# A change to a kernel

A Trainium2 kernel in raw Bass. Each change is traced through the code before it is run; then its result is given, and at the end why.

## The inputs

From the reference program:

~~~python
D_MODEL = 2048
BATCH = 1
SEQ = 512
DEPTH = 1
HG_WIDTH = 1024
HG_HEADS = 8
HG_HEAD_DIM = HG_WIDTH // HG_HEADS
HG_CHUNK = 32
RW_WIDTH = 1024
RW_HEAD_DIM = 64
RW_HEADS = RW_WIDTH // RW_HEAD_DIM
RW_DECAY_LORA = 64
RW_AAA_LORA = 64
RW_MV_LORA = 32
RW_GATE_LORA = 160
RW_SHIFT_WIDTH = 3 * RW_WIDTH + RW_DECAY_LORA + RW_AAA_LORA + RW_GATE_LORA
IN_WIDTH = 4 * HG_WIDTH + RW_SHIFT_WIDTH + 2 * D_MODEL
IN_SPLITS = (HG_WIDTH, 2 * HG_WIDTH, 3 * HG_WIDTH, 4 * HG_WIDTH,
             4 * HG_WIDTH + RW_SHIFT_WIDTH, 4 * HG_WIDTH + RW_SHIFT_WIDTH + D_MODEL)
RW_SPLITS = (RW_WIDTH, 2 * RW_WIDTH, 3 * RW_WIDTH, 3 * RW_WIDTH + RW_DECAY_LORA,
             3 * RW_WIDTH + RW_DECAY_LORA + RW_AAA_LORA)
N_GROUPS = 4
EXPERTS_PER_GROUP = 8
N_EXPERTS = N_GROUPS * EXPERTS_PER_GROUP
TOP_K_IN_GROUP = 2
D_EXPERT = 512
DISPATCH_BLOCK = 128
NORM_EPS = 1e-6
RW_GN_EPS = 64e-5
kernel_name = 'hybrid_hgrn2_rwkv7_hier_moe'
~~~

The reference program's inputs, by name, type and shape:

~~~text
x: float32 [1, 512, 2048]
norm_mix_w: float32 [1, 2048]
w_in: float32 [1, 2048, 11552]
hgrn_lb_raw: float32 [1, 1024]
hgrn_onorm_w: float32 [1, 128]
rw_mu: float32 [1, 3360]
rw_w0: float32 [1, 1024]
rw_w_up: float32 [1, 64, 1024]
rw_a0: float32 [1, 1024]
rw_a_up: float32 [1, 64, 1024]
rw_g_up: float32 [1, 160, 1024]
rw_k_k: float32 [1, 1024]
rw_k_a: float32 [1, 1024]
rw_r_k: float32 [1, 16, 64]
rw_ln_w: float32 [1, 1024]
rw_ln_b: float32 [1, 1024]
rw_v0: float32 [0, 1024]
rw_v_down: float32 [0, 1024, 32]
rw_v_up: float32 [0, 32, 1024]
w_branch_hg: float32 [1, 1024, 2048]
w_branch_rw: float32 [1, 1024, 2048]
w_out: float32 [1, 2048, 2048]
norm_ffn_w: float32 [1, 2048]
router_group_w: float32 [1, 2048, 4]
router_group_b: float32 [1, 4]
router_expert_w: float32 [1, 2048, 32]
router_expert_b: float32 [1, 32]
expert_w_gate: float32 [1, 32, 2048, 512]
expert_w_up: float32 [1, 32, 2048, 512]
expert_w_down: float32 [1, 32, 512, 2048]
final_norm_w: float32 [2048]
~~~

## The kernel

This version passes the check below. Parts that the changes do not touch are left out, as marked.

~~~python
from contextlib import ExitStack
import numpy as np
import concourse.bass as bass
from concourse import mybir
ALU = mybir.AluOpType
ACT = mybir.ActivationFunctionType
F32 = mybir.dt.float32
F32R = mybir.dt.float32r
BF16 = mybir.dt.bfloat16
I32 = mybir.dt.int32
U32 = mybir.dt.uint32
AX_X = mybir.AxisListType.X
P = 128
D = 2048
T = 512
KT = D // P
TT = T // P
WIDTH = 1024
HEADS = WIDTH // P
HG_CHUNK = 32
RW_CHUNK = 64
# ... lines 22 to 24 left out
N_GROUPS, PER_GROUP = 4, 8
N_EXPERTS = N_GROUPS * PER_GROUP
D_EXPERT = 512
SLOTS = 64
UP_ROWS, DOWN_ROWS = 8, 2
PAIRS, DOWNS = KT // UP_ROWS, D_EXPERT // (P * DOWN_ROWS)
MAX_BLOCKS = 2 * T // SLOTS + N_EXPERTS
HG_GATES = 2
# ... lines 33 to 35 left out
N_COLUMNS = MAX_BLOCKS + 4
NORM_EPS = 1e-6
GN_EPS = 64e-5
PASSES = 3
CONST = {n: i for i, n in enumerate(
# ... lines 41 to 61 left out
    step = {m: (x >= m) & (x < 2 * m) & (s > t) for m in (1, 2, 4, 8, 16, 32)}
# ... lines 63 to 90 left out
class Order:
    def __init__(self, eng, sem, base=0):
        self.eng, self.sem, self.base, self.n = eng, sem, base, 0
    def done(self, ins):
        self.n += 1
        ins.then_inc(self.sem, 1)
    def wait(self):
        self.eng.wait_ge(self.sem, self.base + self.n)
def wait_apart(eng, passed, sem, value):
    eng.wait_ge(sem, value)
    eng.sem_inc(passed, 1)
# ... lines 102 to 106 left out
    k, which = n // PASSES, n % PASSES
# ... lines 108 to 137 left out
def phase_norm(nc, io, keep):
    with ExitStack() as ctx:
# ... lines 140 to 142 left out
        rows = mem.sb("param_rows", [P, P])
        var, rstd, tmp = mem.sb("x_var", [P, TT]), mem.sb("x_rstd", [P, TT]), mem.sb("x_rstd_tmp", [P, TT])
# ... lines 145 to 147 left out
        x_in = [mem.sem(f"x_in{t}") for t in range(TT)]
# ... lines 149 to 152 left out
        sq_done, ms_ready, act_o, dve_o = mem.sem("sq_done", "ms_ready", "norm_act_o", "norm_dve_o")
# ... lines 154 to 247 left out
        def _(pe):
            ident = keep["const"][:, CONST["ident"], :]
# ... lines 250 to 283 left out
def branch_params(dve, keep):
# ... lines 285 to 287 left out
    e, one, lb, rest = (keep["lb"][:, j, :] for j in range(4))
# ... lines 289 to 302 left out
def phase_hgrn(nc, io, keep, block, sems):
    UNITS = 4 + HG_GATES
# ... lines 305 to 308 left out
    with ExitStack() as ctx:
# ... lines 310 to 331 left out
        dve_o, act_o, const_ready = sems.sem("hg_dve_o", "hg_act_o", "hg_const_ready")
# ... lines 333 to 344 left out
        def columns(i, u):
# ... lines 346 to 382 left out
        def _(act):
# ... lines 384 to 435 left out
            def square(i):
                act.wait_ge(o_done, i + 1)
                act.activation(o_sq[:], o_ps[:], ACT.Square).then_inc(sq_ready, 1)
                act.wait_ge(sq_ready, i + 1)
                act.activation(sq_hi[:], o_sq[:], ACT.Copy).then_inc(sq_split, 1)
# ... lines 441 to 447 left out
            dve.tensor_copy(ones_r[:], keep["const"][:, CONST["ones"], :])
# ... lines 449 to 513 left out
        def _(pe):
            pe.sem_inc(ring["unit_done"], 2)
            ident = keep["const"][:, CONST["ident"], :]
            def head(i, last):
# ... lines 518 to 526 left out
                at = [3 * PASSES * KT]
# ... lines 528 to 592 left out
def phase_rwkv(nc, io, keep, block, sems, early):
    PAIRS = HEADS
# ... lines 595 to 598 left out
    UNITS = 3 + HG_GATES
# ... lines 600 to 607 left out
    with ExitStack() as ctx:
# ... lines 609 to 621 left out
        kbd_r, kbd, step = mem.shared(("rw_kbd_r", [P, 2, T], F32R), ("rw_kbd", [P, QUADS, 4, RW_CHUNK], F32),
                                      ("rw_step", [P, 2, 2, QUADS, RW_CHUNK], F32))
# ... lines 624 to 646 left out
        dve_o, act_o, low_copied, low_ready = sems.sem("rw_dve_o", "rw_act_o", "low_copied", "low_ready")
# ... lines 648 to 668 left out
        keep.update(ring_before=BEFORE, rw_gate_stored=gate_stored, rw_gates=16 * (HG_GATES * (PAIRS - 1) + LAST_UNITS),
                    rw_last_y=last_y, rw_y_stored=y_stored)
# ... lines 671 to 726 left out
        def _(act):
# ... lines 728 to 752 left out
            def pair(p, q, half, last):
# ... lines 754 to 852 left out
        def _(dve):
            const = lambda n, half: keep["const"][:, CONST[n], RW_CHUNK * half:RW_CHUNK * half + RW_CHUNK]
# ... lines 855 to 878 left out
            def pair(p, q, half, last):
# ... lines 880 to 887 left out
                for u in (1, 2):
                    n = FIRST + UNITS * (q - 1) + u
                    dve.wait_ge(z_read[n % 2], TURN + UNITS * half + n // 2 + 2)
# ... lines 891 to 1007 left out
                if last:
                    y_f, y_hi = y_out[:, 0, :].bitcast(F32), keep["y_hi"][:, KT - 1, :]
                    ring_used(dve, ring, BEFORE - 1)
                    dve.wait_ge(y_ready, PAIRS)
                    dve.tensor_copy(y_hi, y_f).then_inc(last_hi, 1)
                    dve.wait_ge(last_hi, 1)
                    tt(keep["y_lo"][:, KT - 1, :], y_f, y_hi.bitcast(F32), ALU.subtract).then_inc(last_y, 1)
# ... lines 1015 to 1017 left out
            dve.scalar_tensor_tensor(center[:], keep["const"][:, CONST["block64"], :], -1.0 / HALF,
                                     keep["const"][:, CONST["ident"], :], ALU.mult, ALU.add)
            dve.tensor_copy(block64_r[:], keep["const"][:, CONST["block64"], :])
# ... lines 1021 to 1031 left out
        def _(pe):
            ident = keep["const"][:, CONST["ident"], :]
# ... lines 1034 to 1044 left out
            def pair(p, q, half, last):
# ... lines 1046 to 1052 left out
                def dense(count):
# ... lines 1054 to 1056 left out
                    for _ in range(own):
                        u, n = at_n[0] // (PASSES * KT), at_n[0] % (PASSES * KT)
                        slot = (q + u) % 2
                        if n == 0:
                            ring_ready(pe, ring, unit0 + u)
                            pe.wait_ge(z_read[slot], TURN + UNITS * half + (FIRST + UNITS * q + u) // 2 + 1)
# ... lines 1063 to 1105 left out
                wait_apart(pe, keep["pe_waits"], tok_by_act, 3 * p + 3)
# ... lines 1107 to 1113 left out
                wait_apart(pe, keep["pe_waits"], xm_ready, 2 * p + 1)
                wait_apart(pe, keep["pe_waits"], mats_ready, 2 * p + 2)
# ... lines 1116 to 1125 left out
                for lv in range(len(LEVELS)):
                    dense(at_level[lv])
                    wait_apart(pe, keep["pe_waits"], ax_t_ready, len(LEVELS) * p + lv + 1)
                    wait_apart(pe, keep["pe_waits"], step_ready, len(LEVELS) * p + lv + 1)
# ... lines 1130 to 1152 left out
                wait_apart(pe, keep["pe_waits"], xm_ready, 2 * p + 2)
# ... lines 1154 to 1166 left out
                wait_apart(pe, keep["pe_waits"], tail_by_act, ACT_TAIL * p + 3)
                wait_apart(pe, keep["pe_waits"], tail_by_dve, DVE_TAIL * p + 3)
# ... lines 1169 to 1184 left out
                wait_apart(pe, keep["pe_waits"], tail_by_act, ACT_TAIL * p + 4)
                wait_apart(pe, keep["pe_waits"], tail_by_dve, DVE_TAIL * p + 4)
# ... lines 1187 to 1191 left out
                wait_apart(pe, keep["pe_waits"], tail_by_dve, DVE_TAIL * p + 6)
                wait_apart(pe, keep["pe_waits"], s_ready, (N_CHUNKS - 1) * (p + 1))
# ... lines 1194 to 1228 left out
def phase_merge(nc, io, keep, block, sems):
# ... lines 1230 to 1234 left out
    with ExitStack() as ctx:
        mem = Memory(nc, ctx)
        m_hi, m_lo = (mem.sb(n, [P, KT, T], F32R) for n in ("merged_hi", "merged_lo"))
        y_hi, y_lo, h, ring, z_in, y_in = (keep[n] for n in ("y_hi", "y_lo", "h", "ring", "z", "mg_y_in"))
# ... lines 1239 to 1244 left out
        parts, sum_ready, sum_hi, sum_lo = sems.sem("mg_parts", "sum_ready", "sum_hi", "sum_lo")
        hn_stored = sems.sem("hn_stored")
        keep["hn_stored"] = hn_stored
        x_in, h_ready, group_done, branches_done, squares = sems.sem(
            "res_x_in", "h_ready", "group_done", "branches_done", "h_squares")
        keep.update(branch_parts=parts, h_squares_done=squares, h_ready=h_ready)
        tile4 = lambda a: a[:].rearrange("p k c -> p (k c)").rearrange("p (a t) -> p a t", t=T)
        half = KT // 2
        one = lambda a, f: a[:, bass.ds(f, 1), :].rearrange("p a t -> p (a t)")
        @block.sync
        def _(sp):
# ... lines 1256 to 1274 left out
            for dst, part in ((y_hi, 1), (y_lo, 0)):
                sp.dma_start(dst[:, 0:half, :].bitcast(F32), rows(0, half, part)).then_inc(y_in[0], 16)
            sp.wait_ge(ring["unit_done"], BEFORE + 2)
            sp.wait_ge(keep["rw_y_stored"], 16 * (HEADS - 1))
            for dst, part in ((y_hi, 1), (y_lo, 0)):
                sp.dma_start(dst[:, half:KT - 1, :].bitcast(F32), rows(half, KT - 1, part)).then_inc(y_in[1], 16)
# ... lines 1281 to 1286 left out
            with sp.Fori(1, half - 1) as j:
                for q in range(2):
                    f = 2 * j + q
                    wait_apart(sp, ring["passed"], parts, f - 1)
                    load_gates(f, q)
                    load_weights(f + 2, merge_slot(q))
            for f in range(KT - 2, KT):
                wait_apart(sp, ring["passed"], parts, f - 1)
# ... lines 1295 to 1304 left out
        def _(pool):
            pool.wait_ge(branches_done, 1)
            for t in range(TT):
                pool.dma_start(h[:, t, :], io["x"][0][t * P:(t + 1) * P, :]).then_inc(x_in, 16)
            rows = io["hn"].rearrange("(t p) d -> p t d", p=P)
            for j in range(N_OUT):
                pool.wait_ge(h_ready, 4 * j + 4)
                pool.dma_start(rows[:, :, NB * j:NB * j + NB], h[:, :, NB * j:NB * j + NB]).then_inc(hn_stored, 16)
        @block.scalar
        def _(act):
# ... lines 1315 to 1318 left out
            with act.Fori(0, half) as j:
                for q in range(2):
# ... lines 1321 to 1323 left out
                    act.activation(one(m_hi, f), merged[:], ACT.Copy).then_inc(sum_hi, 1)
            act.sem_inc(squares, 1)
            for j in range(N_OUT):
# ... lines 1327 to 1329 left out
                for t in range(TT):
                    act.wait_ge(h_ready, 4 * j + t + 1)
                    act.wait_ge(squares, 4 * j + t + 1)
                    act.activation(merged[:], h[:, t, NB * j:NB * j + NB], ACT.Square,
                                   accum_out=keep["h_squares"][:, t, j:j + 1]).then_inc(squares, 1)
        @block.vector
        def _(dve):
            dve.wait_ge(keep["rw_gate_stored"], keep["rw_gates"])
            with dve.Fori(0, half) as j:
                for q in range(2):
# ... lines 1340 to 1343 left out
                    dve.tensor_tensor(part_r[:], z[q][1], gates[q][:, 1, :], ALU.mult).then_inc(parts, 1)
                    dve.wait_ge(parts, f + 1)
# ... lines 1346 to 1348 left out
                    dve.tensor_tensor(one(m_lo, f), merged[:], one(m_hi, f).bitcast(F32), ALU.subtract).then_inc(sum_lo, 1)
            dve.wait_ge(parts, KT)
            dve.sem_inc(branches_done, 1)
            for j in range(N_OUT):
# ... lines 1353 to 1357 left out
                dve.wait_ge(x_in, 16 * TT)
# ... lines 1359 to 1363 left out
        def _(pe):
# ... lines 1365 to 1375 left out
            with pe.Fori(1, half) as j:
                for q in range(2):
                    f = 2 * j + q
                    ring_ready(pe, ring, BEFORE + f)
                    pe.wait_ge(parts, f - 1)
# ... lines 1381 to 1415 left out
    rows = slice(UP_ROWS // 2 * piece, UP_ROWS // 2 * (piece + 1))
# ... lines 1417 to 1421 left out
def route_loads(sp, io, keep):
    pre, router_in = keep["pre"], keep["router_in"]
    sp.wait_ge(keep["branch_parts"], KT)
    for part, key in ((slice(0, N_GROUPS), "router_group"), (slice(N_GROUPS, N_GROUPS + N_EXPERTS), "router_expert")):
        sp.dma_start(pre["w_router"][:, :, part], k_tiles(io[key + "_w"][0])).then_inc(router_in, 16)
        n = part.stop - part.start
        sp.dma_start(pre["bias"][:, part], io[key + "_b"].to_broadcast([P, n])).then_inc(router_in, 16)
    sp.dma_start(pre["places"], io["square_constants"][:, len(CONST), :]).then_inc(router_in, 16)
    sp.dma_start(pre["w_perm"][:].rearrange("p (n j) -> p n j", j=UP_ROWS),
                 io["norm_ffn_w"].rearrange("a (n p j) -> p (a n) j", p=P, j=UP_ROWS)).then_inc(router_in, 16)
def route_consts(dve, keep):
    pre, made = keep["pre"], Order(dve, keep["const_made"], keep["params_made"])
    ramp, ident = keep["const"][:, CONST["ramp"], :], keep["const"][:, CONST["ident"], :]
# ... lines 1435 to 1475 left out
def moe_tiles(mem, keep):
# ... lines 1477 to 1480 left out
    w_gate, w_up = [weight("gate0")], [weight("up0")]
# ... lines 1482 to 1499 left out
    keep.update(w_gate=[[w, w] for w in w_gate], w_up=[[w, w] for w in w_up], w_down=w_down)
    keep["ex_y_hi"], keep["rt_words"] = mem.shared(("ex_y_high", [P, D], F32R), ("rt_words", [P, D], F32))
def phase_route(nc, io, keep, block, mem, sems):
# ... lines 1503 to 1506 left out
    bank = keep["banks"]
# ... lines 1508 to 1520 left out
    wt_table, tok_f = mem.sb("wt_table", [P, N_COLUMNS]), mem.sb("tok_f", [P, N_COLUMNS])
    rs_choice = mem.sb("rt_rs_choice", [P, 2, TT])
    keep["first_tok"] = first_tok
    keep.update(rs_slot=rs_slot, rs_table=rs_table, wt_table=wt_table, tok_f=tok_f)
    first_then_pair = mem.sb("rt_then_ex_w1", [P, 2 * D])
    h_t = [first_then_pair[:, T * s:T * s + T] for s in range(4)]
    second = {"w_gate": first_then_pair[:].rearrange("p (j f) -> p j f", f=D_EXPERT), "w_up": mem.sb("ex_w_up0b", [P, UP_ROWS, D_EXPERT])}
    for key in ("w_gate", "w_up"):
        keep[key][0][1] = second[key]
    var, rstd, tmp = (mem.sb("h_" + n, [P, TT]) for n in ("var", "rstd", "rstd_tmp"))
    lg = mem.sb("logits", [P, TT, NL])
    one = lambda n: mem.sb("rt_" + n, [P, TT, 1])
# ... lines 1533 to 1539 left out
    slot_e, late_e, part = by_expert(0, 0), by_expert(0, 1), by_group_of(0, 2)
# ... lines 1541 to 1548 left out
    iota = keep["const"][:, CONST["ramp"]:CONST["ramp"] + TT, :]
# ... lines 1550 to 1561 left out
    dve_o, turned, h_t_ready, odd_ready, lgt_done, lgt_read, act_done, pe_done = sems.sem(
# ... lines 1563 to 1565 left out
    at = {}
    after = lambda eng, name: eng.wait_ge(dve_o, at[name])
# ... lines 1568 to 1588 left out
        order = Order(dve, dve_o)
        tt, ts, stt = dve.tensor_tensor, dve.tensor_scalar, dve.scalar_tensor_tensor
        def step(ins):
            order.done(ins)
            order.wait()
# ... lines 1594 to 1687 left out
        order = keep["route_order"]
        tt = dve.tensor_tensor
        def step(ins):
            order.done(ins)
            order.wait()
# ... lines 1693 to 1704 left out
        order = keep["route_order"]
        tt, ts, stt = dve.tensor_tensor, dve.tensor_scalar, dve.scalar_tensor_tensor
        def step(ins):
            order.done(ins)
            order.wait()
# ... lines 1710 to 1752 left out
        order = keep["route_order"]
# ... lines 1754 to 1757 left out
    def _(pool):
# ... lines 1759 to 1762 left out
        pool.memset(keep["xg_both"][:], 0.0).then_inc(zero_ready, 1)
        pool.wait_ge(keep["hn_stored"], 16 * TT)
    @block.scalar
    def _(act):
# ... lines 1767 to 1773 left out
        act.activation(tmp[:], rstd[:], ACT.Sqrt).then_inc(act_done, 1)
# ... lines 1775 to 1785 left out
    def _(pe):
        ident, ones = keep["const"][:, CONST["ident"], :], keep["const"][:, CONST["ones"], :]
# ... lines 1788 to 1838 left out
    def tables(pe):
        ident = keep["const"][:, CONST["ident"], :]
# ... lines 1841 to 1845 left out
        pe.matmul(expert_ps, of_expert[:], ident, start=True, stop=True, skip_group_check=True).then_inc(pe_done, 1)
# ... lines 1847 to 1852 left out
def phase_experts(nc, io, keep, block, mem, sems):
    UNITS, PARTS = 2, 4
    w_gate, w_up, w_down, pair_in, down_in = (keep[n] for n in ("w_gate", "w_up", "w_down", "pair_in", "down_in"))
    DC = D_EXPERT // P
    HALF_D = D // 2
    GROUPS = D // D_EXPERT
    SPREAD = TT * GROUPS
    SPREAD_BANKS = (6, 7, 2, 3, 0, 1, 5, 6, 2, 3, 0, 1, 6, 7, 2, 3)
    EARLY_ADDS = 10
    idx = mem.sb("ex_idx", [P, 1], U32)
    w_slot, tok_slot = mem.sb("ex_w_slot", [P, 1]), mem.sb("ex_tok_slot", [P, 1])
    parts = mem.sb("fin_parts", [P, 2, TT])
    var, ms, rstd, root = (mem.sb("fin_" + n, [P, TT + 1]) for n in ("var", "ms", "rstd", "root"))
    h, xg, w_perm, bank = keep["h"], keep["xg"], keep["pre"]["w_perm"], keep["banks"]
    y, y_hi, y_lo = keep["ex_y"], keep["ex_y_hi"], keep["ex_y_lo"]
    x_t = keep["x_t"]
    sig, h_sb = keep["pre"]["lg_t"], keep["pre"]["w_router"][:].rearrange("p k n -> p (k n)")[:, 0:D_EXPERT]
    act_g = sig
    h_t = keep["const"][:, CONST["step8_step16"]:, :].rearrange("p a k -> p (a k)").rearrange("p (c s) -> p c s", s=SLOTS)
    four = lambda a, n: a[:, CONST[n]:CONST[n] + TT, :].rearrange("p a t -> p (a t)")
    to_token, iota = four(keep["const_r"], "ones"), four(keep["const"], "ramp")
    gate_up, down_ps = bank[4], [bank[0], bank[1]]
    x_one = [bank[n][:].rearrange("p (k s) -> p k s", s=SLOTS) for n in (2, 3)]
    x_two = [bank[n][:].rearrange("p (k s) -> p k s", s=P) for n in (2, 3, 6, 7)]
    h_ps = bank[5][:].rearrange("p (k s) -> p k s", s=SLOTS)[:, 0:DC, :]
    by_c = lambda a, c: a[:].rearrange("p (k c f) -> p k c f", k=2, f=D_EXPERT)[:, :, c, :]
# ... lines 1879 to 1888 stand in the diff
    x_turned, x_ready, product_done, sig_ready, gated, h_done, h_turned, h_ready, down_done, y_read = sems.sem(
        "ex_x_turned", "ex_x_ready", "ex_product_done", "ex_sig_ready", "ex_gated", "ex_h_done", "ex_h_turned",
        "ex_h_ready", "ex_down_done", "ex_y_read")
    w_ready, to_token_ready, y_hi_done, y_lo_done, spread_done, added = sems.sem(
        "ex_w_ready", "ex_to_token_ready", "ex_y_hi_done", "ex_y_lo_done", "ex_spread_done", "ex_added")
    w_final_in, squared, ms_ready, root_done, dve_o, finished, stored = sems.sem(
        "fin_w_in", "fin_squared", "fin_ms_ready", "fin_root_done", "fin_dve_o", "fin_finished", "fin_stored")
# ... lines 1896 to 1903 stand in the diff
                scale = w_perm[:, 8 * g:8 * g + 8].rearrange("p (k a) -> p k a", a=1).to_broadcast([P, 8, SLOTS])
                dve.tensor_tensor(x_t[:, 8 * g:8 * g + 8, halves[s]], x_one[g], scale, ALU.mult).then_inc(x_ready, 1)
        def copy_two(turned):
            for g in range(4):
                dve.wait_ge(x_turned, turned + g + 1)
                scale = w_perm[:, 4 * g:4 * g + 4].rearrange("p (k a) -> p k a", a=1).to_broadcast([P, 4, P])
                dve.tensor_tensor(x_t[:, 4 * g:4 * g + 4, :], x_two[g], scale, ALU.mult).then_inc(x_ready, 1)
# ... lines 1911 to 1915 left out
            dve.scalar_tensor_tensor(h_sb[high, :], gate_up[high, :], rs[u][high, :], act_g[high, :], ALU.mult,
                                     ALU.mult).then_inc(h_done, 1)
        def add(o, base):
            t, f = o // GROUPS, D_EXPERT * (o % GROUPS)
            dve.wait_ge(spread_done, base + o + 1)
            part = h[:, t, f:f + D_EXPERT]
            dve.tensor_tensor(part, bank[SPREAD_BANKS[o]][:], part, ALU.add).then_inc(added, 1)
# ... lines 1923 to 1929 stand in the diff
                    add(o, base)
            gate(i, 0)
# ... lines 1932 to 1947 stand in the diff
        copy_one(0, 0)
        keep["route_slot_tables"](dve)
# ... lines 1950 to 1994 stand in the diff
            if n == PAIRS - 1:
                wait_apart(sp, loads_passed, product_done, b)
            else:
                wait_apart(sp, loads_passed, unit_used, UNITS * b + n + 1)
            load_pair(sp, io, keep, e, n, u)
        def late(b, u, e):
            pair(b, u, e, PAIRS - 1)
            downs(b, e)
        def downs(b, e):
            for n in range(DOWNS):
                if n == DOWNS - 1:
                    wait_apart(sp, loads_passed, down_done, 2 * b)
                else:
                    wait_apart(sp, loads_passed, unit_used, UNITS * b + UNITS + PAIRS + n)
                load_down(sp, io, keep, e, n)
        STATIC = N_EXPERTS - 4
        slot = lambda b: slice(b, b + 1)
        for piece, (used, count) in enumerate(((half_used, 1), (unit_used, 2 * UNITS + 1))):
            wait_apart(sp, loads_passed, used, count)
            load_piece(sp, io, keep, slot(2), 0, 0, piece, (half_in[0], pair_in[0][0])[piece])
        for piece, (used, count) in enumerate(((half_used, 2), (product_done, 1))):
            wait_apart(sp, loads_passed, used, count)
            load_piece(sp, io, keep, slot(1), 1, 1, piece, (half_in[1], pair_in[1][0])[piece])
        downs(1, slot(1))
        pair(3, 1, slot(3), 0)
        late(2, 0, slot(2))
        with sp.Fori(2, STATIC - 2, 2) as i:
            for u in range(2):
                pair(i + u + 2, u, bass.ds(i + u + 2, 1), 0)
                late(i + u + 1, 1 - u, bass.ds(i + u + 1, 1))
        pair(STATIC, 0, slot(STATIC), 0)
        late(STATIC - 1, 1, slot(STATIC - 1))
        n_blocks = blocks(sp)
        sp.wait_ge(keep["route_steps"], keep["route_at"]["blocks"])
        def expert(b):
            return bass.ds(sp.value_load(keep["blk_expert"][0:1, bass.ds(b - STATIC, 1)], min_val=0, max_val=N_EXPERTS - 1), 1)
        last = sp.value_load(keep["n_blocks"][:, 1:2], min_val=N_EXPERTS - 2, max_val=MAX_BLOCKS - 2)
        with sp.Fori(STATIC, last, 2) as i:
            e0, e1, e2 = (expert(i + n) for n in range(3))
            pair(i + 1, 1, e1, 0)
            late(i, 0, e0)
            pair(i + 2, 0, e2, 0)
            late(i + 1, 1, e1)
# ... lines 2038 to 2050 stand in the diff
            return pool.indirect_dma_start(into, None, io["hn"], bass.IndirectOffsetOnAxis(ap=rows, axis=0),
                                           bounds_check=T - 1, oob_is_err=False)
        pool.wait_ge(keep["route_steps"], keep["route_at"]["first_tokens"])
        fetch(xg[0], keep["first_tok"][:]).then_inc(first_x_in, 16)
        pool.wait_ge(keep["route_steps"], keep["route_at"]["tokens"])
# ... lines 2056 to 2077 stand in the diff
                for k, part in enumerate(halves):
                    f = HALF_D * k + D_EXPERT * c
                    act.activation(y[halves[u], f:f + D_EXPERT], down_ps[c][part, :], ACT.Copy,
                                   scale=w_slot[part, :]).then_inc(y_read, 1)
                if u == 1:
                    act.wait_ge(y_read, 4 * b + 2 * c + 6)
# ... lines 2084 to 2106 stand in the diff
        idents = (keep["const"][low, CONST["ident"], low], keep["const"][high, CONST["ident"], high])
        n_blocks = blocks(pe)
        pe.sem_inc(unit_used, 2 * UNITS)
        pe.sem_inc(y_read, 4)
        pe.sem_inc(spread_done, SPREAD)
        pe.sem_inc(added, SPREAD)
        pe.sem_inc(y_lo_done, 1)
        def turn_one(s, arrived, landed):
            wait_apart(pe, keep["pe_waits"], arrived, landed)
            for g in range(2):
# ... lines 2117 to 2120 left out
                mm.then_inc(x_turned, 1)
        def turn_two(groups):
            for g in groups:
                for k in range(4):
                    n, j = divmod(4 * g + k, UP_ROWS)
                    rows = keep["xg_both"][:].rearrange("s (d j) -> s d j", j=UP_ROWS)[:, P * n:P * n + P, j]
                    mm = pe.transpose(x_two[g][:, k, :], rows, whole)
                mm.then_inc(x_turned, 1)
        def spread(t, i, groups=range(GROUPS)):
            base = 8 * i
            if t == 0:
                pe.wait_ge(to_token_ready, i)
                pe.wait_ge(y_lo_done, i + 1)
            for g in groups:
                o, f = GROUPS * t + g, D_EXPERT * g
                b = SPREAD_BANKS[o]
                if b in SPREAD_BANKS[:o]:
                    last = max(n for n in range(o) if SPREAD_BANKS[n] == b)
                    wait_apart(pe, keep["pe_waits"], added, base + last + 1)
                rows = to_token[:, P * t:P * t + P]
                pe.matmul(bank[b][:], rows, y_hi[:, f:f + D_EXPERT], start=True, stop=False, skip_group_check=True)
                pe.matmul(bank[b][:], rows, y_lo[:, f:f + D_EXPERT], start=False, stop=True,
                          skip_group_check=True).then_inc(spread_done, 1)
        def gate_up_part(i, u, m, first):
            b, n, second_half = i + u, m // 2, m % 2
            if (m, u) in ((0, 0), (2, 1)):
                if not first or u:
                    pe.wait_ge(half_in[u], 32)
            if not second_half and n == 0:
                wait_apart(pe, keep["pe_waits"], pair_in[n][u], 16 * i + 32)
            elif not second_half:
                wait_apart(pe, keep["pe_waits"], pair_in[n][0], 32 * b + 32)
            for j in range(4 * second_half, 4 * second_half + 4):
# ... lines 2154 to 2157 left out
                mm = pe.matmul(gate_up[high, :], x_t[:, k, halves[u]], w_up[n][u][:, j, :], start=start, stop=stop,
# ... lines 2159 to 2161 left out
            elif second_half:
                mm.then_inc(unit_used, 1)
            elif first and u == 0:
                mm.then_inc(half_used, 1)
        def hidden(b):
            wait_apart(pe, keep["pe_waits"], h_done, b + 1)
            for k in range(DC):
                n, j = divmod(k, DOWN_ROWS)
                columns = h_sb[high, :].rearrange("s (n p j) -> s n j p", p=P, j=DOWN_ROWS)[:, n, j, :]
                mm = pe.transpose(h_ps[:, k, :], columns, idents[1])
            mm.then_inc(h_turned, 1)
        def down(i, u, first):
            b = i + u
            pe.wait_ge(h_ready, b + 1)
            for k in range(DC):
                n, j = divmod(k, DOWN_ROWS)
                if j == 0:
                    wait_apart(pe, keep["pe_waits"], down_in[n], 16 * b + 16)
                for c in range(2):
                    if k == 0:
                        pe.wait_ge(y_read, 4 * b + 2 * c + 2)
                        if u == 0 and not first:
                            last = max(o for o in range(SPREAD) if SPREAD_BANKS[o] == c)
                            wait_apart(pe, keep["pe_waits"], added, 8 * i + last + 1)
                    lo_c, hi_c = D_EXPERT * c, HALF_D + D_EXPERT * c
                    pe.matmul(down_ps[c][low, :], h_t[:, k, :], w_down[n][:, j, lo_c:lo_c + D_EXPERT], start=(k == 0),
                              stop=(k == DC - 1), skip_group_check=True)
                    mm = pe.matmul(down_ps[c][high, :], h_t[:, k, :], w_down[n][:, j, hi_c:hi_c + D_EXPERT],
                                   start=(k == 0), stop=(k == DC - 1), skip_group_check=True)
                    if k == DC - 1:
# ... lines 2192 to 2198 stand in the diff
                if first and m == 1:
                    keep["route_tables"](pe)
                if not first and 0 < m < PARTS - 1:
                    spread(m - 1, i)
            if first:
                keep["route_weights"](pe)
                hidden(i)
            else:
                spread(2, i)
                spread(3, i, (0, 1))
                hidden(i)
                spread(3, i, (2, 3))
            down(i, 0, first)
            if first:
                turn_one(1, x_in, 16)
                pe.wait_ge(x_ready, 4)
            for m in range(PARTS):
# ... lines 2216 to 2245 stand in the diff
        keep["z"].append(tiles.psum("in_z1", [P, T]))
        keep["z_read"] = mem.sem("in_z_read0", "in_z_read1")
        keep["mg_y_in"] = mem.sem("mg_y_in0", "mg_y_in1")
        keep["xn_half_used"] = mem.sem("xn_half_used")
        for n in ("router_in", "router_ready", "const_made", "zero_ready"):
            keep[n] = mem.sem("rt_" + n)
        keep["pair_in"] = [mem.sem("ex_pair_in0a", "ex_pair_in0b"), [mem.sem("ex_pair_in1")] * 2]
# ... lines 2253 to 2272 left out
        keep["n_blocks"], keep["blk_expert"] = moe.sb("n_blocks", [1, 2], I32), moe.sb("blk_expert", [1, MAX_BLOCKS + 2], I32)
        keep["banks"] = [moe.psum(f"bank{b}", [P, T]) for b in range(8)]
        phase_route(nc, io, keep, block, moe, mem)
        phase_experts(nc, io, keep, block, moe, mem)
def build(nc, io):
    with ExitStack() as ctx:
        mem = Memory(nc, ctx)
        keep = {
            "par": mem.sb("par", [P, P]), "one_ka": mem.sb("one_minus_k_a", [P, HEADS]),
            "lb": mem.sb("lb", [P, 4, HEADS]), "weights": mem.sb("weights", [P, 2, TT]),
            "pool_waits": mem.sem("pool_waits_passed"), "pe_waits": mem.sem("pe_waits_passed"),
        }
        io["pool_waits"] = keep["pool_waits"]
# ... lines 2286 to 2304 left out
    io = {n: nc.dram_tensor(f"in_{n}_dram", a.shape, mybir.dt.from_np(a.dtype), kind="ExternalInput").ap()
          for n, a in arrays.items()}
# ... lines 2307 to 2310 left out
        io[n] = nc.dram_tensor(f"scratch_{n}", shape, dt).ap()
# ... lines 2312 to 2321 left out
~~~

## The check

Each version is built for the chip and then run in the instruction-level simulator with its race detector on. The run must end, and the outputs must be finite and agree with the reference within bounds. A version can fail by a data race, a semaphore race, a deadlock, NaN or inf, wrong values, a read of memory that it has not written, or a refusal by the build. The simulator fills memory that was never written with NaN and refuses most reads of bytes that still belong to an earlier tile.

## Change 1, to the kernel above

~~~diff
--- before.py
+++ after.py
@@ -1879,10 +1879,14 @@
     low, high = slice(0, SLOTS), slice(SLOTS, P)
     halves = (low, high)
     rs = keep["rs_slot"]
-    w_final, junk = (w[0][0][:].rearrange("p j f -> p (j f)")[:, 0:D] for w in (w_gate, w_up))
-    LAST_BANKS = (6, 7, 2, 3, 4, 5, 0, 1)
-    pieces = [(t, slice(0, D)) for t in range(TT - 1)] + [
-        (TT - 1, slice(0, D // 2)), (TT - 1, slice(D // 2, 3 * D // 4)), (TT - 1, slice(3 * D // 4, D))]
+    quarter = lambda w, n: w[0][0][:, 4 * n:4 * n + 4, :].rearrange("p j f -> p (j f)")
+    w_final, junk = quarter(w_gate, 0), quarter(w_up, 0)
+    staged = [quarter(w_gate, 1), quarter(w_up, 1)]
+    h_slot = keep["xg_both"]
+    tok_wide = keep["const"][:, CONST["ones"] + 1, :]
+    same_token = keep["const_r"][:, CONST["ones"], :]
+    FINAL_BANKS = (7, 2, 3, 6)
+    h_rows = io["ys"][0:T, :].rearrange("(t p) d -> p t d", p=P)
     unit_used, half_used = sems.sem("ex_unit_used", "ex_half_used")
     half_in = sems.sem("ex_half_in0", "ex_half_in1")
     idx_ready, loads_passed, first_x_in, x_in = sems.sem("ex_idx_ready", "ex_loads_passed", "ex_first_x_in", "ex_x_in")
@@ -1896,8 +1900,11 @@
     def blocks(eng):
         eng.wait_ge(keep["route_steps"], keep["route_at"]["n_blocks"])
         return eng.value_load(keep["n_blocks"][:, 0:1], min_val=N_EXPERTS, max_val=MAX_BLOCKS)
+    def last_pair(eng):
+        return eng.value_load(keep["n_blocks"][:, 1:2], min_val=N_EXPERTS - 2, max_val=MAX_BLOCKS - 2)
     @block.vector
     def _(dve):
+        whole = keep["const"][:, CONST["ident"], :]
         def copy_one(s, turned):
             for g in range(2):
                 dve.wait_ge(x_turned, turned + g + 1)
@@ -1923,7 +1930,21 @@
         def slot_values(b, u):
             dve.tensor_copy(rs[1 - u][:], keep["rs_table"][:, bass.ds(b + 1, 1)])
             dve.tensor_copy(w_slot[:], keep["wt_table"][:, bass.ds(b, 1)]).then_inc(w_ready, 1)
-        def pair(i, first):
+        order = Order(dve, dve_o)
+        def step(ins):
+            order.done(ins)
+            order.wait()
+        def roots(c, seen):
+            dve.tensor_scalar(ms[:, c], var[:, c], 1.0 / D, NORM_EPS, ALU.mult, ALU.add).then_inc(ms_ready, 1)
+            dve.wait_ge(root_done, seen)
+            step(dve.reciprocal(rstd[:, c], root[:, c]))
+            step(dve.tensor_tensor(var[:, c], rstd[:, c], rstd[:, c], ALU.mult))
+            step(dve.tensor_tensor(var[:, c], var[:, c], ms[:, c], ALU.mult))
+            step(dve.tensor_scalar(var[:, c], var[:, c], -0.5, 1.5, ALU.mult, ALU.add))
+            step(dve.tensor_tensor(rstd[:, c], var[:, c], rstd[:, c], ALU.mult))
+        def finish(t):
+            dve.scalar_tensor_tensor(staged[t % 2], h[:, t, :], rstd[:, t:t + 1], w_final, ALU.mult, ALU.mult).then_inc(finished, 1)
+        def pair(i, first, final=False):
             base = 8 * i
             if not first:
                 for o in range(EARLY_ADDS):
@@ -1932,16 +1953,33 @@
             if first:
                 keep["route_weight_table"](dve)
             slot_values(i, 0)
-            dve.tensor_copy(tok_slot[:], keep["tok_f"][:, bass.ds(i, 1)])
+            copied = dve.tensor_copy(tok_slot[:], keep["tok_f"][:, bass.ds(i, 1)])
+            if final:
+                order.done(copied)
             if first:
                 copy_one(1, 2)
             if not first:
                 for o in range(EARLY_ADDS, SPREAD):
                     add(o, base)
+            if final:
+                order.wait()
+                dve.tensor_scalar(tok_wide, whole, 0.0, tok_slot[:], ALU.mult, ALU.add).then_inc(to_token_ready, 2)
+                dve.wait_ge(squared, TT)
+                roots(slice(0, TT), 1)
+                dve.wait_ge(w_final_in, 16)
+                finish(0)
+                finish(1)
             gate(i + 1, 1)
             slot_values(i + 1, 1)
-            dve.tensor_scalar(to_token, iota, tok_slot[:], None, ALU.is_equal).then_inc(to_token_ready, 2)
-            copy_two(2 * i + 4)
+            if final:
+                dve.wait_ge(half_used, 3)
+                dve.tensor_scalar(same_token, bank[6][:, 0:P], tok_slot[:], None, ALU.is_equal).then_inc(to_token_ready, 2)
+                for t in range(2, TT):
+                    dve.wait_ge(stored, 16 * (t - 1))
+                    finish(t)
+            else:
+                dve.tensor_scalar(to_token, iota, tok_slot[:], None, ALU.is_equal).then_inc(to_token_ready, 2)
+                copy_two(2 * i + 4)
             for c in range(2):
                 dve.wait_ge(y_hi_done, i + c + 1)
                 dve.tensor_tensor(by_c(y_lo, c), by_c(y, c), by_c(y_hi, c).bitcast(F32), ALU.subtract).then_inc(y_lo_done, 1)
@@ -1950,45 +1988,22 @@
         keep["route_rest"](dve)
         n_blocks = blocks(dve)
         pair(0, True)
-        with dve.Fori(2, n_blocks, 2) as i:
+        last = last_pair(dve)
+        with dve.Fori(2, last, 2) as i:
             pair(i, False)
-        order = Order(dve, dve_o)
-        def step(ins):
-            order.done(ins)
-            order.wait()
-        def last_add(e, base):
-            c, t, k = e // (2 * TT), e // 2 % TT, e % 2
+        pair(last, False, True)
+        base = 8 * n_blocks
+        dve.wait_ge(first_x_in, 32)
+        for e in range(4):
+            c, k = e // 2, e % 2
             f = HALF_D * k + D_EXPERT * c
             dve.wait_ge(spread_done, base + e + 1)
-            part = h[:, t, f:f + D_EXPERT]
-            dve.tensor_tensor(part, bank[LAST_BANKS[e % 8]][:], part, ALU.add).then_inc(added, 1)
-        def scales(g):
-            c = slice(2 * g, 2 * g + 2)
-            dve.wait_ge(squared, TT + 2 * g + 2)
-            step(dve.tensor_tensor(var[:, c], parts[:, 0, c], parts[:, 1, c], ALU.add))
-            dve.tensor_scalar(ms[:, c], var[:, c], 1.0 / D, NORM_EPS, ALU.mult, ALU.add).then_inc(ms_ready, 1)
-            dve.wait_ge(root_done, g + 1)
-            step(dve.reciprocal(rstd[:, c], root[:, c]))
-            step(dve.tensor_tensor(var[:, c], rstd[:, c], rstd[:, c], ALU.mult))
-            step(dve.tensor_tensor(var[:, c], var[:, c], ms[:, c], ALU.mult))
-            step(dve.tensor_scalar(var[:, c], var[:, c], -0.5, 1.5, ALU.mult, ALU.add))
-            step(dve.tensor_tensor(rstd[:, c], var[:, c], rstd[:, c], ALU.mult))
-        def finish(t):
-            for part in (p for at, p in pieces if at == t):
-                dve.scalar_tensor_tensor(h[:, t, part], h[:, t, part], rstd[:, t:t + 1], w_final[:, part], ALU.mult,
-                                         ALU.mult).then_inc(finished, 1)
-        base = 8 * n_blocks
-        dve.wait_ge(w_final_in, 16)
-        for e in range(SPREAD - 2):
-            last_add(e, base)
-        scales(0)
-        finish(0)
-        for e in range(SPREAD - 2, SPREAD):
-            last_add(e, base)
-        finish(1)
-        scales(1)
-        finish(2)
-        finish(3)
+            part = h_slot[:, f:f + D_EXPERT]
+            dve.tensor_tensor(part, bank[FINAL_BANKS[e]][:], part, ALU.add).then_inc(added, 1)
+        dve.wait_ge(squared, TT + 2)
+        step(dve.tensor_tensor(var[:, TT:TT + 1], parts[:, 0, 0:1], parts[:, 1, 0:1], ALU.add))
+        roots(slice(TT, TT + 1), 2)
+        dve.scalar_tensor_tensor(h_slot[:], h_slot[:], rstd[:, TT:TT + 1], w_final, ALU.mult, ALU.mult).then_inc(finished, 1)
     @block.sync
     def _(sp):
         def pair(b, u, e, n):
@@ -2038,13 +2053,22 @@
         e0, e1 = (expert(last + n) for n in range(2))
         pair(last + 1, 1, e1, 0)
         late(last, 0, e0)
-        late(last + 1, 1, e1)
         wait_apart(sp, loads_passed, unit_used, UNITS * n_blocks + 1)
         sp.dma_start(w_final, io["final_norm_w"].rearrange("(a d) -> a d", a=1).to_broadcast([P, D])).then_inc(w_final_in, 16)
-        for n, (t, part) in enumerate(pieces):
-            sp.wait_ge(finished, n + 1)
-            sp.dma_start(io["out"][0, t * P:(t + 1) * P, part], h[:, t, part]).then_inc(stored, 16)
-        sp.wait_ge(stored, 16 * len(pieces))
+        def store_h(t):
+            wait_apart(sp, loads_passed, added, 8 * last + GROUPS * (t + 1))
+            sp.dma_start(h_rows[:, t, :], h[:, t, :]).then_inc(half_in[0], 16)
+        store_h(0)
+        store_h(1)
+        pair(last + 1, 1, e1, PAIRS - 1)
+        store_h(2)
+        store_h(3)
+        downs(last + 1, e1)
+        for t in range(TT):
+            sp.wait_ge(finished, t + 1)
+            sp.dma_start(io["out"][0, t * P:(t + 1) * P, :], staged[t % 2]).then_inc(stored, 16)
+        sp.wait_ge(stored, 16 * TT)
+        sp.wait_ge(keep["hn_stored"], 16 * (TT + 1))
     @block.gpsimd
     def _(pool):
         def fetch(into, rows):
@@ -2056,22 +2080,47 @@
         pool.wait_ge(x_turned, 2)
         fetch(keep["xg_both"][:], keep["tok_table"][:, 0:1]).then_inc(x_in, 16)
         n_blocks = blocks(pool)
-        with pool.Fori(0, n_blocks, 2) as i:
+        last = last_pair(pool)
+        with pool.Fori(0, last, 2) as i:
             wait_apart(pool, keep["pool_waits"], x_turned, 2 * i + 4)
             pool.tensor_copy(idx[:], keep["tok_table"][:, bass.ds(i + 2, 1)]).then_inc(idx_ready, 2)
             wait_apart(pool, keep["pool_waits"], idx_ready, i + 2)
             fetch(keep["xg_both"][:], idx[:]).then_inc(x_in, 16)
+        wait_apart(pool, keep["pool_waits"], x_turned, 2 * last + 4)
+        pool.wait_ge(half_in[0], 32 + 16 * TT)
+        pool.indirect_dma_start(h_slot[:], None, io["ys"][0:T, :], bass.IndirectOffsetOnAxis(ap=idx[:], axis=0),
+                                bounds_check=T - 1, oob_is_err=False).then_inc(first_x_in, 16)
+        pool.wait_ge(stored, 16 * TT)
+        pool.wait_ge(finished, TT + 1)
+        pool.indirect_dma_start(io["out"][0], bass.IndirectOffsetOnAxis(ap=idx[:], axis=0), h_slot[:], None,
+                                bounds_check=T - 1, oob_is_err=False).then_inc(keep["hn_stored"], 16)
     @block.scalar
     def _(act):
         keep["route_exps"](act)
         n_blocks = blocks(act)
-        def one(b, i, u, first):
+        def square(t, i):
+            act.wait_ge(added, 8 * i + GROUPS * (t + 1))
+            if t:
+                act.wait_ge(squared, t)
+            act.activation(junk, h[:, t, :], ACT.Square, accum_out=var[:, t:t + 1]).then_inc(squared, 1)
+        def one(b, i, u, first, final=False):
+            if final and u == 0:
+                act.wait_ge(unit_used, UNITS * n_blocks + 1)
+                square(0, i)
+                square(1, i)
             act.wait_ge(product_done, b + 1)
             act.activation(sig[low, :], gate_up[low, :], ACT.Sigmoid, scale=rs[u][low, :]).then_inc(sig_ready, 1)
             act.wait_ge(h_turned, b + 1)
             act.activation(h_t, h_ps, ACT.Copy).then_inc(h_ready, 1)
             if u == 0 and not first:
                 act.wait_ge(spread_done, 8 * i + SPREAD)
+            if final and u == 0:
+                square(2, i)
+                square(3, i)
+                act.wait_ge(ms_ready, 1)
+                act.activation(root[:, 0:TT], ms[:, 0:TT], ACT.Sqrt).then_inc(root_done, 1)
+                act.wait_ge(w_ready, b + 1)
+                act.activation(root[:, TT:TT + 1], w_slot[:], ACT.Sigmoid)
             act.wait_ge(w_ready, b + 1)
             for c in range(2):
                 act.wait_ge(down_done, 2 * b + c + 1)
@@ -2084,23 +2133,23 @@
                     act.activation(by_c(y_hi, c), by_c(y, c), ACT.Copy).then_inc(y_hi_done, 1)
         for u in range(2):
             one(u, 0, u, True)
-        with act.Fori(2, n_blocks, 2) as i:
+        last = last_pair(act)
+        with act.Fori(2, last, 2) as i:
             for u in range(2):
                 one(i + u, i, u, False)
+        for u in range(2):
+            one(last + u, last, u, False, True)
         base = 8 * n_blocks
         act.activation(root[:, TT:TT + 1], w_slot[:], ACT.Sqrt)
         for c in range(2):
-            for t in range(TT):
-                act.wait_ge(added, base + 2 * TT * c + 2 * t + 2)
-                if c or t:
-                    act.wait_ge(squared, TT * c + t)
-                columns = slice(D_EXPERT * c, D_EXPERT * (c + 1))
-                two = lambda a: a.rearrange("p (k f) -> p k f", k=2)[:, :, columns]
-                act.activation(two(junk), two(h[:, t, :]), ACT.Square, accum_out=parts[:, c, t:t + 1]).then_inc(squared, 1)
-                if c and t % 2:
-                    g = t // 2
-                    act.wait_ge(ms_ready, g + 1)
-                    act.activation(root[:, 2 * g:2 * g + 2], ms[:, 2 * g:2 * g + 2], ACT.Sqrt).then_inc(root_done, 1)
+            act.wait_ge(added, base + 2 * c + 2)
+            if c:
+                act.wait_ge(squared, TT + 1)
+            columns = slice(D_EXPERT * c, D_EXPERT * (c + 1))
+            two = lambda a: a.rearrange("p (k f) -> p k f", k=2)[:, :, columns]
+            act.activation(two(junk), two(h_slot[:]), ACT.Square, accum_out=parts[:, c, 0:1]).then_inc(squared, 1)
+        act.wait_ge(ms_ready, 2)
+        act.activation(root[:, TT:TT + 1], ms[:, TT:TT + 1], ACT.Sqrt).then_inc(root_done, 1)
     @block.tensor
     def _(pe):
         whole = keep["const"][:, CONST["ident"], :]
@@ -2192,7 +2241,7 @@
                         mm.then_inc(down_done, 1)
                 if k < DC - 1 and j == DOWN_ROWS - 1:
                     mm.then_inc(unit_used, 1)
-        def pair(i, first):
+        def pair(i, first, final=False):
             pe.wait_ge(x_ready, 2 * i + (2 if first else 4))
             for m in range(PARTS):
                 gate_up_part(i, 0, m, first)
@@ -2216,30 +2265,31 @@
                 gate_up_part(i, 1, m, first)
             if not first:
                 wait_apart(pe, keep["pe_waits"], added, 8 * i + SPREAD)
-            wait_apart(pe, keep["pe_waits"], x_in, 8 * i + 32)
-            turn_two((0, 1, 2))
-            hidden(i + 1)
-            turn_two((3,))
+            if final:
+                wait_apart(pe, keep["pe_waits"], to_token_ready, last + 2)
+                pe.matmul(bank[6][:, 0:P], tok_wide, whole, start=True, stop=True, skip_group_check=True).then_inc(half_used, 1)
+                hidden(i + 1)
+            else:
+                wait_apart(pe, keep["pe_waits"], x_in, 8 * i + 32)
+                turn_two((0, 1, 2))
+                hidden(i + 1)
+                turn_two((3,))
             down(i, 1, first)
         turn_one(0, first_x_in, 16)
         pair(0, True)
-        with pe.Fori(2, n_blocks, 2) as i:
+        last = last_pair(pe)
+        with pe.Fori(2, last, 2) as i:
             pair(i, False)
-        for e in range(SPREAD):
-            c, t, k = e // (2 * TT), e // 2 % TT, e % 2
-            b, f = LAST_BANKS[e % 8], HALF_D * k + D_EXPERT * c
-            if e == 0:
-                pe.wait_ge(to_token_ready, n_blocks)
-            if e % 8 == 0:
+        pair(last, False, True)
+        wait_apart(pe, keep["pe_waits"], to_token_ready, last + 4)
+        for e in range(4):
+            c, k = e // 2, e % 2
+            f = HALF_D * k + D_EXPERT * c
+            if k == 0:
                 wait_apart(pe, keep["pe_waits"], y_lo_done, n_blocks + c)
-            if e == 7:
-                wait_apart(pe, keep["pe_waits"], y_read, 4 * n_blocks + 4)
-            if e >= 8:
-                wait_apart(pe, keep["pe_waits"], added, 8 * n_blocks + e - 7)
-            rows = to_token[:, P * t:P * t + P]
-            pe.matmul(bank[b][:], rows, y_hi[:, f:f + D_EXPERT], start=True, stop=False, skip_group_check=True)
-            pe.matmul(bank[b][:], rows, y_lo[:, f:f + D_EXPERT], start=False, stop=True,
-                      skip_group_check=True).then_inc(spread_done, 1)
+            out = bank[FINAL_BANKS[e]][:]
+            pe.matmul(out, same_token, y_hi[:, f:f + D_EXPERT], start=True, stop=False, skip_group_check=True)
+            pe.matmul(out, same_token, y_lo[:, f:f + D_EXPERT], start=False, stop=True, skip_group_check=True).then_inc(spread_done, 1)
 def phase_trunk(nc, io, keep, trunk):
     with ExitStack() as ctx:
         mem, tiles = Memory(nc, ctx), Memory(nc, trunk)
~~~

### Trace

1. The diff, hunk by hunk.
 - Names: `quarter` splits `w_gate[0][0]` and `w_up[0][0]` into w_final, junk and two `staged` buffers. `h_slot` aliases `xg_both`, and `tok_wide`, `same_token`, `FINAL_BANKS` and `h_rows` (in `io["ys"]`) are new.
 - `last_pair` loads `n_blocks[:,1:2]`.
 - Vector: `roots`, `finish` and a peeled final pair.
 - Sync: `w_final` is loaded earlier, h is stored to DRAM on `half_in[0]`, and four output stores go from `staged`.
 - Pool: one fewer prefetch, then a gather into `h_slot` and a scatter into `out`.
 - Scalar: squares move into the final pair, and a dummy Sigmoid is added.
 - Tensor: a transpose-like matmul into bank 6, then four products into banks 7, 2, 3, 6.

2. Is the last pair peeled with the right counts? `added` and `spread_done` start at 16 and gain 16 per pair from i=2, so pair `last` begins at 8*last+16-16 = 8*last and ends at 8*last+16 = 8*n_blocks, with n_blocks = last+2. The closing adds wait for `base + e + 1` with `base = 8 * n_blocks`. The counts agree.

3. Is `w_gate[0][0]` free when w_final overwrites it? `unit_used` starts at 4 and gains 2 per block: one at m=1 and one in `down` at k=1. The wait `UNITS * n_blocks + 1` = 2*last+5 is met by block `last` at m=1, the last read of the u=0 tile. No later load has u=0: the loop's final `pair(i + 2, 0, e2, 0)` loads block `last`. Scalar writes junk after its own wait for the same value, and Vector writes `staged` after `w_final_in`, which follows Sync's wait. The reuse is closed.

4. Can the new orders deadlock? Sync after `late(last, 0, e0)` waits for `added` 8*last+4 and +8, then loads the second pair of last+1. Adds 0 to 9 need spreads 0 to 9, which Tensor issues before `hidden(i)`; of this pair's adds those spreads need only earlier ones (spread 8 waits for base+3). Scalar's squares 0 and 1 need added +8, before the sigmoid that `gate(i, 0)` needs; `EARLY_ADDS = 10` puts those adds ahead of the gate. Squares 2 and 3 need adds to +16, which Vector makes after its gate without Scalar. `roots` waits for `root_done` 1, and Scalar's Sqrt waits for `ms_ready` 1, already incremented. The stores come after `downs(last+1)`, which needs block `last`'s `down_done`; Tensor reaches that without them. No cycle appears.

5. Is the token comparison right? `tok_wide[s, j]` = tok[s]; the matmul with the identity gives bank6[j, s] = tok[s]; `is_equal` against `tok_slot` on partition j gives a symmetric matrix. `half_used` gets 2 in the first pair (m=0 and m=2), so 3 is the new matmul. `to_token_ready` is `last` before the final pair, then last+2, then last+4, as Tensor waits. `tok_wide` may overlay `to_token`, but it is written after all 16 adds, so the spreads have read it. Bank 6 is rewritten at e=3, after last+4, when Vector has read it. The definition of `const_r` is left out. The arithmetic holds.

6. Is `h_slot` free, and is idx right? `x_turned` reaches 2*(last-2)+8 = 2*last+4 after `turn_two` in pair last-2, which is what Pool waits for. idx then holds column `last`. The gather waits for `half_in[0]` at 32+64 = 96, the whole sum of the earlier loads and four stores, so mixed completions do not matter. Tensor's wait for 32 on that semaphore was met long before. A token in both blocks produces two equal rows, so either scatter write is the same. Out-of-range rows are skipped.

7. Scalar's dummy writes to `root[:, TT:TT+1]`: the Sigmoid precedes y activations whose `y_read` Scalar itself awaits for u=1, before the dummy Sqrt; that Sqrt precedes squares whose count returns through `ms_ready` 2. The Trainium skill calls the Scalar queue strict FIFO. Vector rewrites `w_slot` after the next block's gate, whose sigmoid follows on Scalar. The body of `gate` is left out.

8. Do `last` names collide? `spread` and `down` assign their own local `last`; Tensor's `pair` reads the outer one only with `final`, after its assignment. Whether `n_blocks` column 1 is written by step `n_blocks` lies in left-out lines.

9. What protects `staged` when it is used a second time? Vector runs `finish(0)` into staged[0] and `finish(1)` into staged[1] before `gate(i + 1, 1)`. Sync later runs
 `sp.wait_ge(finished, t + 1)` and `sp.dma_start(io["out"]..., staged[t % 2]).then_inc(stored, 16)`.
 For t=0 and t=1 nothing waits on `stored` between the two. With `finished` already able to be 2, both stores are in flight at once on one semaphore. Vector then runs `dve.wait_ge(stored, 16 * (t - 1))`: at t=2 it waits for 16 and writes staged[0].

10. Which increments can make that 16? Store 0 adds 16 in all and store 1 adds 16 in all. The Trainium skill, on DMA, says that engines finish independently, that completion is not FIFO per issuing engine, and that two DMAs in flight on one semaphore can fill each other's count. So 16 can come partly from store 1 while store 0 still reads staged[0]. At t=3 the wait for 32 has the same fault, since store 2 may already be issued after `finished` 3.

11. Does any other edge order store 0 before `finish(2)`? Between them Vector waits on the gate's semaphores and on `half_used` 3. None follows a completion of store 0; Sync issues no wait on `stored` until `sp.wait_ge(stored, 16 * TT)`, after all four. Other DMA waits in the printed text take the whole sum of the DMAs that can be in flight or keep separate semaphores, such as `x_in[t]` and `y_in[0]`, `y_in[1]`. This one is neither.

12. The remaining ends: `hn_stored` ends at 16*(TT+1), which Sync awaits; the scatter follows `stored` 64 and `finished` 5, both exact. `y_lo_done` starts at 1 and ends at n_blocks+1, matching `n_blocks + c`.

13. Weighing: the counts, banks and arithmetic hold as far as printed. The one fault is the partial wait on `stored`, which two unordered stores can meet. It is a semaphore race first, and the overwrite of staged[0] is its consequence. The forecast is that the race detector reports the wait at t=2; it would pass only if two DMAs of one queue were taken as completing in order.

Verdict before the run: it fails with a semaphore race (chance of passing: 22 in 100).

### Result

The version failed with a semaphore race.

~~~text
SemaphoreRace: DVE (I-8450) waits for semaphore $249 fin_stored >= 16, which can be met by SP (I-8869) (incremented it to 16) and also by SP (I-8871) (incremented it to 32): on hardware the wait may pass after either.
~~~

## Trying a fix

Steps 9 and 10 found this. DVE's `fin_stored` >= 16 is the wait at t=2; SP I-8869 and I-8871 are stores 0 and 1, both in flight. Making SP await each store before issuing the next also mends the wait for 32 at t=3.

~~~diff
--- before.py
+++ after.py
@@ -2066,4 +2066,6 @@
         downs(last + 1, e1)
         for t in range(TT):
+            if t:
+                sp.wait_ge(stored, 16 * t)
             sp.wait_ge(finished, t + 1)
             sp.dma_start(io["out"][0, t * P:(t + 1) * P, :], staged[t % 2]).then_inc(stored, 16)
~~~

Store 1 now follows the full 16 of store 0, and store 2 follows 32, so every increment beyond Vector's counts is ordered after the increments it counted. The new waits need only stores already issued, so they close no cycle, and no semaphore or memory is added. The main risk is a second fault that the first one hid, such as a race on a reused buffer or wrong values in the last block. Chance of passing: 80 in 100.

The patched version passed the check.

The run confirms that Sync's wait between stores closes the reported race at t=2 and leaves no fault that the check finds; the patched version was not run on a chip. The patch cures the fault but adds more order than the buffers need: neighbouring stores use different buffers of `staged` and can no longer overlap. The rest of the change stands.

## Why change 1 failed

The rule comes from the Trainium skill's DMA page: when two transfers in flight share one semaphore, a partial count does not say which has finished. Between such transfers, an increment beyond the count is harmless only when it is ordered after the wait or after the increments that the wait counted.

A chip could be harmed: `finish(2)` may overwrite `staged[0]` while store 0 still reads it. That was not run.

The passing kernel stored `h` in place and waited on `stored` only for the whole sum.

The trace in hindsight. The forecast was right. Steps 9 and 10 decided it, and step 11 rightly left no other edge between store 0 and the rewrite.

Recounted, these hold: the final pair runs `added` from 8*last to 8*last+16; `unit_used` reaches 2*last+5; `x_turned` reaches 2*last+4; `half_in[0]` reaches 96.

The first result settles the wait at t=2. The wait for 32 at t=3, named in step 10, was not reported. The patched version orders both, and its pass shows no second fault that the check finds.

Step 5 left the definition of `const_r` open, step 7 the body of `gate`, and step 8 the writer of column 1 of `n_blocks`. The pass of the patched version supports these only in the simulator.

To carry over. When several DMAs share one semaphore, a wait for part of their sum frees a particular buffer only if every increment that it does not count is ordered after the wait or after the increments that it counts. A semaphore for each buffer, a wait between the DMAs, or a wait for the sum of all the DMAs in flight can each give that order.
